# Residual block with S5 and HGRN mixers, convolutional feed-forward and norms

A Trainium2 kernel in Tile, and a series of changes to it. Each change is traced through the code, then its result is given.

The kernel pushes 256 tokens of width 2048 through a normalised input projection, an S5 and an HGRN branch, an output projection, a gated feed-forward with a short convolution, and a final norm. All weight matmuls form one list of steps: `load_step` runs six steps ahead, `split_step` runs two ahead and makes F32R high and low parts, and `st.mm` adds three products per chunk into an `mm` PSUM tile. Epilogues wait in `later` and are emitted one step after their job. The generators `side_s5` and `side_hgrn` are emitted between steps as `credit` allows, or in full when a step names one in `need`. Tile's semaphores order the engines, and the slots of tags such as `u4` (26), `tmp` (6), `rl` (2) and `ax` (2) limit what is live.

## The inputs

The reference program's inputs, by name, type and shape:

~~~text
x: float32 [1, 256, 2048]
ln_mix_g: float32 [1, 2048]
w_in: float32 [1, 2048, 9216]
s5_a_re: float32 [1, 64, 64]
s5_a_im: float32 [1, 64, 64]
s5_log_dt: float32 [1, 64]
s5_b_re: float32 [1, 64, 64, 16]
s5_b_im: float32 [1, 64, 64, 16]
s5_c_re: float32 [1, 64, 16, 64]
s5_c_im: float32 [1, 64, 16, 64]
s5_d: float32 [1, 64, 16]
s5_w_glu: float32 [1, 1024, 1024]
s5_b_glu: float32 [1, 1024]
w_proj_s5: float32 [1, 1024, 2048]
hgrn_lb_logits: float32 [2, 1024]
hgrn_norm_g: float32 [1, 1024]
w_proj_hgrn: float32 [1, 1024, 2048]
w_out: float32 [1, 2048, 2048]
ln_ffn_g: float32 [1, 2048]
w_up: float32 [1, 2048, 11264]
conv_w: float32 [1, 3, 11264]
conv_b: float32 [1, 11264]
w_down: float32 [1, 5632, 2048]
ln_final_g: float32 [2048]
~~~

## The kernel

This version passes the check below. Parts that the changes do not touch are left out, as marked.

~~~python
import math
from contextlib import ExitStack
import numpy as np
import concourse.bass as bass
import concourse.tile as tile
from concourse import mybir
from concourse._compat import with_exitstack
F32 = mybir.dt.float32
F32R = mybir.dt.float32r
I32 = mybir.dt.int32
U8 = mybir.dt.uint8
AF = mybir.ActivationFunctionType
ALU = mybir.AluOpType
P = 128
D = 2048
T = 256
NKC = D // P
WID = 1024
NF = 5632
EPS = 1e-6
S5_MAX_RE = -1e-4
TWO_PI = float(np.nextafter(np.float32(2 * math.pi), np.float32(0)))
HALF_PI = float(np.float32(math.pi / 2))
ROUND = 12582912.0
ROUND12 = 3072.0
C_ID, C_IOTA, C_IOTA16, C_GG, C_CM = 0, 128, 144, 160, 162
C_N = 166
LEVELS = (1, 2, 4, 8, 16, 32, 64)
def _constants():
    f = np.zeros((P, C_N), np.float32)
    f[:, C_ID:C_ID + P] = np.eye(P)
    f[:, C_IOTA:C_IOTA + 16] = np.arange(16)
    f[:, C_IOTA16:C_IOTA16 + 16] = 16 * np.arange(16)
    p = np.arange(P)
    f[:, C_GG] = p < 64
    f[:, C_GG + 1] = p >= 64
    even = (p // 16) % 2 == 0
    f[:, C_CM] = even
    f[:, C_CM + 1] = ~even
    f[:, C_CM + 2] = -1.0 * even
    f[:, C_CM + 3] = -1.0 * ~even
    s, t = np.meshgrid(p, p, indexing="ij")
    m = np.stack([(s // (2 * L) == t // (2 * L)) & ((s // L) % 2 == 0) & ((t // L) % 2 == 1) for L in LEVELS], 1)
    return f, np.ascontiguousarray(m.astype(np.float32))
def _inv_two_pi():
    parts, rest = [], 1.0 / (2.0 * math.pi)
    for _ in range(3):
        e = math.floor(math.log2(rest))
        q = 2.0 ** (e - 11)
        v = math.floor(rest / q) * q
        parts.append(v)
        rest -= v
    return parts
@with_exitstack
def kernel_body(
    ctx: ExitStack,
    tc: tile.TileContext,
    cst_f, cst_m,
    x, ln_mix_g, w_in, a_re, a_im, log_dt, b_re, b_im, c_re, c_im, s5_d, w_glu, b_glu, w_proj_s5,
    lb_logits, norm_g, w_proj_hgrn, w_out, ln_ffn_g, w_up, conv_w, conv_b, w_down, ln_final_g,
    out,
):
    nc = tc.nc
    V, A, G, S, PE = nc.vector, nc.scalar, nc.gpsimd, nc.sync, nc.tensor
    LA = 2
    LOAD_AHEAD = 6
    CREDIT = 1.4
    cst = ctx.enter_context(tc.tile_pool(name="cst", bufs=1))
    wp = ctx.enter_context(tc.tile_pool(name="wp", bufs=1))
    up = ctx.enter_context(tc.tile_pool(name="up", bufs=1))
    tp = ctx.enter_context(tc.tile_pool(name="tp", bufs=1))
    psm = ctx.enter_context(tc.tile_pool(name="psm", bufs=2, space=bass.MemoryType.PSUM))
    psb = ctx.enter_context(tc.tile_pool(name="psb", bufs=1, space=bass.MemoryType.PSUM))
    psx = ctx.enter_context(tc.tile_pool(name="psx", bufs=2, space=bass.MemoryType.PSUM))
    dram = ctx.enter_context(tc.tile_pool(name="dram", bufs=1, space=bass.MemoryType.DRAM))
    N_UNITS = 26
    uid = [0]
    def unit(dt=F32):
        uid[0] += 1
        return up.tile([P, 1024], dt, tag="u4", name=f"u{uid[0]}", bufs=N_UNITS)
    def tmp(dt=F32):
        uid[0] += 1
        return tp.tile([P, 512], dt, tag="tmp", name=f"t{uid[0]}", bufs=6)
    def reload_tile():
        uid[0] += 1
        return tp.tile([P, 512], F32, tag="rl", name=f"rl{uid[0]}", bufs=2)
    def scratch():
        uid[0] += 1
        return dram.tile([P, 512], F32, name=f"d{uid[0]}")
    def axbank():
        uid[0] += 1
        return psx.tile([P, 512], F32, tag="ax", name=f"ax{uid[0]}")
    def v3(t, n):
        return t.rearrange("p (a b) -> p a b", a=n)
    class Chunks:
        def __init__(self, n, dt=F32):
            self.units = [unit(dt) for _ in range(n // 4)]
        def at(self, k, n=1):
            return self.units[k // 4][:, (k % 4) * T:(k % 4 + n) * T]
    cf = cst.tile([P, C_N], F32, name="cf")
    S.dma_start(out=cf, in_=cst_f)
    ident = cf[:, C_ID:C_ID + P]
    x_tok = [[unit() for _ in range(2)] for _ in range(2)]
    for c in range(2):
        for j in range(2):
            for h in range(2):
                S.dma_start(
                    out=x_tok[j][c][:, h * 512:(h + 1) * 512],
                    in_=x[0, j * P:(j + 1) * P, c * 1024 + h * 512:c * 1024 + (h + 1) * 512],
                )
    pack = unit()
    packA, packB = pack[0:104, 0:P], pack[0:64, P:2 * P]
    packC = [pack[0:P if i < 2 else 96, (2 + i) * P:(3 + i) * P] for i in range(3)]
    def rows(ap):
        return ap.rearrange("o (r c) -> (o r) c", c=P)
    A.dma_start(out=packA[0:16, :], in_=rows(ln_mix_g))
    A.dma_start(out=packA[16:32, :], in_=rows(lb_logits))
    G.dma_start(out=packA[32:40, :], in_=s5_d.rearrange("o (r g) c -> (o r) (g c)", g=8))
    G.dma_start(out=packA[40:48, :], in_=rows(b_glu))
    G.dma_start(out=packA[48:56, :], in_=rows(norm_g))
    A.dma_start(out=packA[56:72, :], in_=rows(ln_ffn_g))
    A.dma_start(out=packA[72:104, :], in_=a_re.rearrange("o (q g) p -> (o q) (g p)", g=2))
    A.dma_start(out=packB[0:32, :], in_=a_im.rearrange("o (q g) p -> (o q) (g p)", g=2))
    ldt = pack[0:64, 5 * P:5 * P + 2]
    G.dma_start(out=ldt[32:64, :], in_=log_dt.rearrange("o (q g) -> (o q) g", g=2))
    cw_rows = conv_w.rearrange("o j (r c) -> (o j r) c", c=P)
    G.dma_start(out=packC[0], in_=cw_rows[0:128, :])
    G.dma_start(out=packC[1], in_=cw_rows[128:256, :])
    G.dma_start(out=packC[2][0:8, :], in_=cw_rows[256:264, :])
    G.dma_start(out=packC[2][8:96, :], in_=rows(conv_b))
    masks = cst.tile([P, len(LEVELS), P], U8, name="masks")
    mraw = unit()
    G.dma_start(out=v3(mraw[:, 0:len(LEVELS) * P], len(LEVELS)), in_=cst_m)
    G.tensor_copy(masks, v3(mraw[:, 0:len(LEVELS) * P], len(LEVELS)))
    ones = cst.tile([P, P], F32, name="ones")
    G.memset(ones, 1.0)
    epsc = cst.tile([P, 1], F32, name="epsc")
    G.memset(epsc, EPS)
    halfpi = cst.tile([P, 1], F32, name="halfpi")
    G.memset(halfpi, HALF_PI)
    colA = cst.tile([P, 104], F32, name="colA")
    colB = cst.tile([P, 64], F32, name="colB")
    colC = cst.tile([P, 352], F32, name="colC")
    g_mix = colA[:, 0:16]
    d_col = colA[:, 32:40]
    bglu_col = colA[:, 40:48]
    ng_col = colA[:, 48:56]
    g_ffn = colA[:, 56:72]
    lb_col = cst.tile([P, 8], F32, name="lb_col")
    oml_col = cst.tile([P, 8], F32, name="oml_col")
    def conv_col(j, n):
        return colC[:, j * 88 + n:j * 88 + n + 1]
# ... lines 153 to 155 left out
    jobs = [0]
    def weight_step(src, mm, need=None, extra_load=None):
        st = Step()
        st.src, st.mm, st.need, st.extra_load = src, mm, need, extra_load
        st.after = None
        steps.append(st)
        return st
    def load_step(st):
        uid[0] += 1
        st.w = wp.tile([P, 1024], F32, tag="wr", name=f"wr{uid[0]}", bufs=4)
        S.dma_start(out=v3(st.w, st.src.shape[1]), in_=st.src)
    def split_step(st):
        uid[0] += 1
        st.wh = wp.tile([P, 1024], F32R, tag="wh", name=f"wh{uid[0]}", bufs=LA + 1)
        st.wl = wp.tile([P, 1024], F32R, tag="wl", name=f"wl{uid[0]}", bufs=LA + 1)
        A.copy(st.wh, st.w)
        V.tensor_tensor(out=st.wl, in0=st.w, in1=st.wh.bitcast(F32), op=ALU.subtract)
    def split_pair(hi, lo, src):
        A.copy(hi, src)
        V.tensor_tensor(out=lo, in0=src, in1=hi.bitcast(F32), op=ALU.subtract)
    def new_job():
        jobs[0] += 1
        return jobs[0]
    def mm_bank():
        uid[0] += 1
        return psm.tile([P, 2, 512], F32, tag="mm", name=f"mm{uid[0]}")
    def fm_job(wap, c0, nkc, xs, epi, need=None, extra_load=None):
        job = new_job()
        box = {}
        ng = nkc // 4
        for g in range(ng):
            def mm(st, g=g):
                if g == 0:
                    box["ps"] = mm_bank()
                ps = box["ps"]
                wh, wl = v3(st.wh, 4), v3(st.wl, 4)
                for j in range(2):
                    for k in range(4):
                        kc = 4 * g + k
                        xh, xl = xs(kc)
                        cols = slice(j * P, (j + 1) * P)
                        first, last = kc == 0, kc == nkc - 1
                        PE.matmul(ps[:, j, :T], wh[:, k, cols], xh, start=first, stop=False)
                        PE.matmul(ps[:, j, :T], wh[:, k, cols], xl, start=False, stop=False)
                        PE.matmul(ps[:, j, :T], wl[:, k, cols], xh, start=False, stop=last)
            src = wap[0, g * 512:(g + 1) * 512, c0:c0 + 256].rearrange("(k p) c -> p k c", p=P)
            st = weight_step(src, mm, need(g) if need else None, extra_load if g == 0 else None)
        st.after = (job, lambda: epi(box["ps"]))
        return job
    def tm_job(wap, c0, width, nkc, kper, xs, epi, need=None, extra_load=None):
        job = new_job()
        box = {}
        ng = nkc // kper
        for g in range(ng):
            def mm(st, g=g):
                if g == 0:
                    box["ps"] = mm_bank()
                ps = box["ps"]
                wh, wl = v3(st.wh, kper), v3(st.wl, kper)
                for k in range(kper):
                    kc = kper * g + k
                    xh, xl = xs(kc)
                    first, last = kc == 0, kc == nkc - 1
                    for j in range(2):
                        tok = slice(j * P, (j + 1) * P)
                        o = ps[:, j, :width]
                        PE.matmul(o, xh[:, tok], wh[:, k, :], start=first, stop=False)
                        PE.matmul(o, xl[:, tok], wh[:, k, :], start=False, stop=False)
                        PE.matmul(o, xh[:, tok], wl[:, k, :], start=False, stop=last)
            src = wap[0, g * kper * P:(g + 1) * kper * P, c0:c0 + width].rearrange("(k p) c -> p k c", p=P)
            st = weight_step(src, mm, need(g) if need else None, extra_load if g == 0 else None)
        st.after = (job, lambda: epi(box["ps"]))
        return job
    def rstd_of(dst, ssum, n, scale):
        v = cst.tile([P, n], F32, tag=f"rs_v{n}", name=f"rsv{uid[0]}")
        s = cst.tile([P, n], F32, tag=f"rs_s{n}", name=f"rss{uid[0]}")
        uid[0] += 1
        A.activation(out=s, in_=ssum, func=AF.Sqrt, bias=epsc, scale=scale)
        V.tensor_scalar(out=v, in0=ssum, scalar1=scale, scalar2=EPS, op0=ALU.mult, op1=ALU.add)
        V.reciprocal(out=dst, in_=s)
        V.tensor_tensor(out=s, in0=dst, in1=dst, op=ALU.mult)
        V.tensor_tensor(out=s, in0=s, in1=v, op=ALU.mult)
        V.tensor_scalar(out=s, in0=s, scalar1=-0.5, scalar2=1.5, op0=ALU.mult, op1=ALU.add)
        V.tensor_tensor(out=dst, in0=dst, in1=s, op=ALU.mult)
    def broadcast_rows(dst, r):
        ax = axbank()
        for j in range(2):
            dg = tp.tile([P, P], F32, tag="dg", name=f"dg{uid[0]}", bufs=2)
            uid[0] += 1
            V.tensor_scalar(out=dg, in0=ident, scalar1=r[:, j:j + 1], scalar2=None, op0=ALU.mult)
            PE.matmul(ax[:, j * P:(j + 1) * P], ones, dg, start=True, stop=True)
        V.tensor_copy(dst, ax[:, :T])
    hT_h = wp.tile([P, NKC, T], F32R, tag="actH", name="hT_h")
    hT_l = wp.tile([P, NKC, T], F32R, tag="actL", name="hT_l")
    R_bc = cst.tile([P, T], F32, name="R_bc")
    xT_dram = [scratch() for _ in range(8)]
    def x_phase():
        ss = cst.tile([P, 2, 4], F32, name="ss_x")
        for c in range(2):
            for j in range(2):
                for h in range(2):
                    junk = tmp()
                    A.activation(out=junk, in_=x_tok[j][c][:, h * 512:(h + 1) * 512], func=AF.Square,
                                 accum_out=ss[:, j, 2 * c + h:2 * c + h + 1])
        ssum = cst.tile([P, 2], F32, name="ssum_x")
        V.tensor_reduce(out=ssum, in_=ss, axis=mybir.AxisListType.X, op=ALU.add)
        r = cst.tile([P, 2], F32, name="r_x")
        rstd_of(r, ssum, 2, 1.0 / D)
        broadcast_rows(R_bc, r)
        ax = axbank()
        PE.transpose(ax[:, 0:104], packA, ident[:104, :104])
        V.tensor_copy(colA, ax[:, 0:104])
        for kp in range(8):
            ax = axbank()
            for a in range(2):
                kc = 2 * kp + a
                for j in range(2):
                    PE.transpose(ax[:, a * T + j * P:a * T + (j + 1) * P],
                                 x_tok[j][kc // 8][:, (kc % 8) * P:(kc % 8 + 1) * P], ident)
            xt = tmp()
            A.copy(xt, ax)
            A.dma_start(out=xT_dram[kp], in_=xt)
            h32 = tmp()
            for a in range(2):
                kc = 2 * kp + a
                V.scalar_tensor_tensor(out=h32[:, a * T:(a + 1) * T], in0=ax[:, a * T:(a + 1) * T],
                                       scalar=g_mix[:, kc:kc + 1], in1=R_bc, op0=ALU.mult, op1=ALU.mult)
            split_pair(hT_h[:, 2 * kp:2 * kp + 2, :], hT_l[:, 2 * kp:2 * kp + 2, :], v3(h32, 2))
    def xs_h(kc):
        return hT_h[:, kc, :], hT_l[:, kc, :]
    u_t = Chunks(8)
    act = {}
    def ensure(name, n=8):
        if name not in act:
            act[name] = Chunks(n)
        return act[name]
    def epi_u(p):
        def epi(ps):
            A.copy(v3(u_t.at(2 * p, 2), 2), ps[:, :, :T])
        return epi
    def epi_q(p):
        def epi(ps):
            A.activation(out=v3(ensure("q").at(2 * p, 2), 2), in_=ps[:, :, :T], func=AF.Silu)
        return epi
    def epi_f(p):
        def epi(ps):
            f, k = ensure("f"), ensure("k")
            t1, t2 = tmp(), tmp()
            A.activation(out=v3(t1, 2), in_=ps[:, :, :T], func=AF.Sigmoid)
            A.activation(out=v3(t2, 2), in_=ps[:, :, :T], func=AF.Sigmoid, scale=-1.0)
            for a in range(2):
                n = 2 * p + a
                A.activation(out=f.at(n), in_=t1[:, a * T:(a + 1) * T], func=AF.Identity,
                             scale=oml_col[:, n:n + 1], bias=lb_col[:, n:n + 1])
                A.activation(out=k.at(n), in_=t2[:, a * T:(a + 1) * T], func=AF.Copy, scale=oml_col[:, n:n + 1])
        return epi
    def epi_spill(dst, func):
        def epi(ps):
            t = tmp()
            A.activation(out=v3(t, 2), in_=ps[:, :, :T], func=func)
            A.dma_start(out=dst, in_=t)
        return epi
    def epi_v(p):
        def epi(ps):
            if "v" not in act:
                act["v"] = [unit(), unit()]
            for j in range(2):
                A.copy(act["v"][j][:, p * 256:(p + 1) * 256], ps[:, j, :256])
        return epi
# ... lines 325 to 341 left out
    def sp_tiles():
        store = unit()
        n = [0]
        def new(dt=F32):
            i = n[0]
            n[0] += 1
            assert i < 32
            t = store[:, i * 32:(i + 1) * 32]
            return t if dt == F32 else t.bitcast(dt)
        return new
    def exp_parts(new, xin):
        w = xin.shape[1]
        def nw(dt=F32):
            return new(dt)[:, 0:w]
# ... lines 356 to 370 left out
    def side_s5():
# ... lines 372 to 406 left out
        mag_c = cst.tile([P, 32], F32, name="mag")
# ... lines 408 to 458 left out
        AB = unit()
# ... lines 460 to 473 left out
        BB = unit()
# ... lines 475 to 486 left out
        CT = {}
        for nm, src, col in (("r", c_re, C_CM), ("i", c_im, C_CM + 2)):
# ... lines 489 to 491 left out
            X = unit()
# ... lines 493 to 510 left out
        zmat = [tp.tile([P, 640], F32, tag="zu", name=f"zmat{i}", bufs=3) for i in range(2)]
        for i in range(2):
            G.memset(zmat[i], 0.0)
        def tables(ct):
            w, r = unit(), unit()
            q0 = 4 * ct
            w4 = w.rearrange("p (q i j) -> p q i j", q=4, i=16)
            V.tensor_tensor(out=w4, in0=tabA[:, q0:q0 + 4, :].unsqueeze(3).to_broadcast([P, 4, 16, 16]),
                            in1=tabB[:, q0:q0 + 4, :].unsqueeze(2).to_broadcast([P, 4, 16, 16]), op=ALU.add)
            V.tensor_scalar(out=r, in0=w, scalar1=ROUND, scalar2=ROUND, op0=ALU.add, op1=ALU.subtract)
            V.tensor_tensor(out=w, in0=w, in1=r, op=ALU.subtract)
            sn, cs = unit(), unit()
            A.activation(out=r, in_=w, func=AF.Abs)
            A.activation(out=sn, in_=w, func=AF.Sin, scale=TWO_PI)
            A.activation(out=cs, in_=r, func=AF.Sin, scale=-TWO_PI, bias=halfpi)
            return sn, cs
        def b_place(ct):
            for i, bb in enumerate((bb_r, bb_i)):
                zv = v3(zmat[i], 4)
                for h in range(2):
                    V.tensor_scalar(out=zv[:, :, 16 * h:16 * h + 16], in0=bb[:, 4 * ct:4 * ct + 4, :],
                                    scalar1=cf[:, C_GG + h:C_GG + h + 1], scalar2=None, op0=ALU.mult)
        def b_trans(ct):
            Bh, Bl = unit(F32R), unit(F32R)
            for i in range(2):
                ax = axbank()
                for qq in range(4):
                    PE.transpose(ax[:, qq * P:(qq + 1) * P], zmat[i][:, qq * P:(qq + 1) * P], ident)
                split_pair(Bh[:, i * 512:(i + 1) * 512], Bl[:, i * 512:(i + 1) * 512], ax)
            ul = unit(F32R)
            split_pair(ul[:, 0:T], ul[:, T:2 * T], u_t.at(ct))
            return Bh, Bl, ul
        def b_proj(Bh, Bl, ul, pair):
            bu = psb.tile([P, 2, 512], F32, tag="bu", name=f"bu{uid[0]}")
            uid[0] += 1
            uh, ulo = ul[:, 0:T], ul[:, T:2 * T]
            for a in range(2):
                for i in range(2):
                    qq = 2 * pair + a
                    c = slice(i * 512 + qq * P, i * 512 + (qq + 1) * P)
                    o = bu[:, a, i * T:(i + 1) * T]
                    PE.matmul(o, Bh[:, c], uh, start=True, stop=False)
                    PE.matmul(o, Bh[:, c], ulo, start=False, stop=False)
                    PE.matmul(o, Bl[:, c], uh, start=False, stop=True)
            return bu
        tab = tables(0)
# ... lines 557 to 560 left out
        for ct in range(8):
            rot = []
            sn, cs = tab
            for pair in range(2):
                bu = b_proj(*Bm, pair)
                yield 0.0
                if pair == 1 and ct < 7:
                    b_place(ct + 1)
                    tab = tables(ct + 1)
                    yield 3.2
                b4 = bu.rearrange("p a (c t) -> p a c t", c=2)
                csb = v3(cs, 4)[:, 2 * pair:2 * pair + 2, :].unsqueeze(2).to_broadcast([P, 2, 2, T])
                snb = v3(sn, 4)[:, 2 * pair:2 * pair + 2, :].unsqueeze(2).to_broadcast([P, 2, 2, T])
                m1, m2, m3 = unit(), unit(), unit()
                def f4(t):
                    return t.rearrange("p (a c t) -> p a c t", a=2, c=2)
                V.tensor_tensor(out=f4(m1), in0=b4, in1=csb, op=ALU.mult)
                V.tensor_tensor(out=f4(m2), in0=b4, in1=snb, op=ALU.mult)
                yield 2.3
                V.tensor_tensor(out=f4(m1)[:, :, 0, :], in0=f4(m1)[:, :, 0, :], in1=f4(m2)[:, :, 1, :], op=ALU.add)
                V.tensor_tensor(out=f4(m1)[:, :, 1, :], in0=f4(m1)[:, :, 1, :], in1=f4(m2)[:, :, 0, :],
                                op=ALU.subtract)
                for a in range(2):
                    q = 4 * ct + 2 * pair + a
                    for i in range(2):
                        sl = slice(a * 512 + i * T, a * 512 + (i + 1) * T)
                        V.tensor_tensor_scan(out=m2[:, sl], data0=mag_c[:, q:q + 1].to_broadcast([P, T]),
                                             data1=m1[:, sl], initial=0.0, op0=ALU.mult, op1=ALU.add)
                yield 2.6
                V.tensor_tensor(out=f4(m1), in0=f4(m2), in1=csb, op=ALU.mult)
                V.tensor_tensor(out=f4(m3), in0=f4(m2), in1=snb, op=ALU.mult)
                rot.append((m1, m3))
                yield 2.3
                if pair == 1 and ct < 7:
                    Bm = b_trans(ct + 1)
                    yield 1.6
            ax = axbank()
            terms = ((0, 0, "r"), (0, 1, "i"), (1, 0, "i"), (1, 1, "nr"))
            for ti, (mi, c, nm) in enumerate(terms):
                for qq in range(4):
                    rhs = rot[qq // 2][mi][:, (qq % 2) * 512 + c * T:(qq % 2) * 512 + (c + 1) * T]
                    PE.matmul(ax[32 * qq:32 * qq + 32, 0:T], CT[nm][:, ct * P + 32 * qq:ct * P + 32 * qq + 32], rhs,
                              start=ti == 0, stop=ti == 3)
            yield 0.0
            V.scalar_tensor_tensor(out=u_t.at(ct), in0=u_t.at(ct), scalar=d_col[:, ct:ct + 1], in1=ax[:, 0:T],
                                   op0=ALU.mult, op1=ALU.add)
            if ct % 4 == 3:
                un = u_t.units[ct // 4]
                A.activation(out=un, in_=un, func=AF.Gelu_apprx_tanh)
                zh, zl = unit(F32R), unit(F32R)
                split_pair(zh, zl, un)
                act.setdefault("z", []).append((zh, zl))
                yield 1.5
            yield 0.4
    def side_hgrn():
        q, k, f = act["q"], act["k"], act["f"]
        PM, TM = {}, {}
        for hg in range(2):
            Q, K, F = q.units[hg], k.units[hg], f.units[hg]
            for hp in range(2):
                PM[hg, hp] = unit()
        def pview(hg, hp):
            return PM[hg, hp][:, 0:768].rearrange("p (h x t) -> p h x t", h=2, x=3)
        def scores(hg, hp):
            ax = axbank()
            Qv, Kv = v3(q.units[hg], 4), v3(k.units[hg], 4)
            for a in range(2):
                for j in range(2):
                    h = 2 * hp + a
                    c = (2 * a + j) * P
                    PE.matmul(ax[:, c:c + P], Kv[:, h, j * P:(j + 1) * P], Qv[:, h, j * P:(j + 1) * P],
                              start=True, stop=True)
            return ax.rearrange("p (h x t) -> p h x t", h=2, x=2)
# ... lines 634 to 644 left out
        TS = [unit(), unit()]
# ... lines 646 to 679 left out
        oss = cst.tile([P, 16], F32, name="o_ss")
        o_sb = [unit(), unit()]
        for hg in range(2):
            for hp in range(2):
                ax = axbank()
                Pv = pview(hg, hp)
                for a in range(2):
                    h = 4 * hg + 2 * hp + a
                    hc = slice(h * P, (h + 1) * P)
                    o0, o1 = ax[:, (2 * a) * P:(2 * a + 1) * P], ax[:, (2 * a + 1) * P:(2 * a + 2) * P]
                    PE.matmul(o0, Pv[:, a, 0, :], vt[0][:, hc], start=True, stop=True)
                    PE.matmul(o1, Pv[:, a, 1, :], vt[0][:, hc], start=True, stop=False)
                    PE.matmul(o1, Pv[:, a, 2, :], vt[1][:, hc], start=False, stop=True)
                A.copy(o_sb[hg][:, hp * 512:(hp + 1) * 512], ax)
                junk = tmp()
                for c in range(4):
                    i = 8 * hg + 4 * hp + c
                    A.activation(out=junk[:, c * P:(c + 1) * P], in_=o_sb[hg][:, hp * 512 + c * P:hp * 512 + (c + 1) * P],
                                 func=AF.Square, accum_out=oss[:, i:i + 1])
                yield 0.5
        rs = cst.tile([P, 16], F32, name="o_rs")
        rstd_of(rs, oss, 16, 1.0 / P)
        act["o"] = []
        for hg in range(2):
            for i in range(8):
                c = slice(i * P, (i + 1) * P)
                A.activation(out=o_sb[hg][:, c], in_=o_sb[hg][:, c], func=AF.Copy, scale=rs[:, 8 * hg + i:8 * hg + i + 1])
        yield 1.0
        for hg in range(2):
            oh, ol = unit(F32R), unit(F32R)
            for hp in range(2):
                ax = axbank()
                for c in range(4):
                    PE.transpose(ax[:, c * P:(c + 1) * P], o_sb[hg][:, (4 * hp + c) * P:(4 * hp + c + 1) * P], ident)
                gt = tmp()
                A.dma_start(out=gt, in_=g_dram[2 * hg + hp])
                yield 0.0
                o32 = tmp()
                for a in range(2):
                    h = 4 * hg + 2 * hp + a
                    V.scalar_tensor_tensor(out=o32[:, a * T:(a + 1) * T], in0=ax[:, a * T:(a + 1) * T],
                                           scalar=ng_col[:, h:h + 1], in1=gt[:, a * T:(a + 1) * T],
                                           op0=ALU.mult, op1=ALU.mult)
                split_pair(oh[:, hp * 512:(hp + 1) * 512], ol[:, hp * 512:(hp + 1) * 512], o32)
                yield 1.3
            act["o"].append((oh, ol))
    def pair_of(name):
        def xs(kc):
            hi, lo = act[name][kc // 4]
            c = slice((kc % 4) * T, (kc % 4 + 1) * T)
            return hi[:, c], lo[:, c]
        return xs
    def epi_glu(p):
        def epi(ps):
            if "z2" not in act:
                act["z2"] = [(unit(F32R), unit(F32R)) for _ in range(2)]
            t = tmp()
            for a in range(2):
                A.activation(out=t[:, a * T:(a + 1) * T], in_=ps[:, a, :T], func=AF.Sigmoid,
                             bias=bglu_col[:, 2 * p + a:2 * p + a + 1])
            z2 = tmp()
            V.tensor_tensor(out=z2, in0=t, in1=u_t.at(2 * p, 2), op=ALU.mult)
            hi, lo = act["z2"][p // 2]
            c = slice((p % 2) * 512, (p % 2 + 1) * 512)
            split_pair(hi[:, c], lo[:, c], z2)
        return epi
    glu_jobs = []
    for p in range(4):
        glu_jobs.append(fm_job(w_glu, 256 * p, 8, pair_of("z"), epi_glu(p),
                               need=lambda g: "s5"))
    box = {}
    def load_into(key, src):
        def f():
            box[key] = reload_tile()
            S.dma_start(out=box[key], in_=src)
        return f
    def epi_ps5(p):
        def epi(ps):
            m = ensure("m1", 16)
            V.tensor_tensor(out=v3(m.at(2 * p, 2), 2), in0=ps[:, :, :T], in1=v3(box["gs", p], 2), op=ALU.mult)
        return epi
    def epi_phg(p):
        def epi(ps):
            if "m" not in act:
                act["m"] = [(unit(F32R), unit(F32R)) for _ in range(4)]
            m = act["m1"].at(2 * p, 2)
            t = tmp()
            V.tensor_tensor(out=v3(t, 2), in0=ps[:, :, :T], in1=v3(box["gh", p], 2), op=ALU.mult)
            V.tensor_tensor(out=t, in0=t, in1=m, op=ALU.add)
            hi, lo = act["m"][p // 2]
            c = slice((p % 2) * 512, (p % 2 + 1) * 512)
            split_pair(hi[:, c], lo[:, c], t)
        return epi
# ... lines 773 to 780 left out
    ss2 = cst.tile([P, 2, 8], F32, name="ss2")
    def epi_out(p):
        def epi(ps):
            if p == 0:
                act["gh"] = wp.tile([P, NKC, T], F32R, tag="actH", name="x2g_h")
                act["gl"] = wp.tile([P, NKC, T], F32R, tag="actL", name="x2g_l")
                x2tok.extend([[unit(), unit()] for _ in range(2)])
            x2 = tmp()
            V.tensor_tensor(out=v3(x2, 2), in0=ps[:, :, :T], in1=v3(box["xT", p], 2), op=ALU.add)
            for a in range(2):
                n = 2 * p + a
                xa = x2[:, a * T:(a + 1) * T]
                A.activation(out=act["gh"][:, n, :], in_=xa, func=AF.Copy, scale=g_ffn[:, n:n + 1])
                V.scalar_tensor_tensor(out=act["gl"][:, n, :], in0=xa, scalar=g_ffn[:, n:n + 1],
                                       in1=act["gh"][:, n, :].bitcast(F32), op0=ALU.mult, op1=ALU.subtract)
            def second():
                ax = axbank()
                for j in range(2):
                    for a in range(2):
                        PE.transpose(ax[:, (2 * j + a) * P:(2 * j + a + 1) * P],
                                     x2[:, a * T + j * P:a * T + (j + 1) * P], ident)
                for j in range(2):
                    dst = x2tok[j][p // 4][:, (p % 4) * 256:(p % 4 + 1) * 256]
                    A.copy(dst, ax[:, j * 256:(j + 1) * 256])
                    junk = tmp()
                    A.activation(out=junk[:, 0:256], in_=dst, func=AF.Square, accum_out=ss2[:, j, p:p + 1])
                if p == 7:
                    ssum = cst.tile([P, 2], F32, name="ssum_2")
                    V.tensor_reduce(out=ssum, in_=ss2, axis=mybir.AxisListType.X, op=ALU.add)
                    r = cst.tile([P, 2], F32, name="r_2")
                    rstd_of(r, ssum, 2, 1.0 / D)
                    act["R2"] = cst.tile([P, T], F32, name="R2_bc")
                    broadcast_rows(act["R2"], r)
            return second
        return epi
    out_jobs = []
    for p in range(8):
        out_jobs.append(fm_job(w_out, 256 * p, 16, pair_of("m"), epi_out(p),
                               need=lambda g: ph_jobs[2 * g + 1], extra_load=load_into(("xT", p), xT_dram[p])))
    NUB = 3
    ubufs = []
    ubi = [0]
    gates = {}
    def xs_x2(kc):
        return act["gh"][:, kc, :], act["gl"][:, kc, :]
    def epi_up(p, half):
        def epi(ps):
            if len(ubufs) < NUB:
                ubufs.append(tp.tile([P, 2, 2 + T], F32, tag="zu", name=f"ub{len(ubufs)}", bufs=3))
                G.memset(ubufs[-1][:, :, 0:2], 0.0)
            ub = ubufs[ubi[0] % NUB]
            ubi[0] += 1
            V.tensor_tensor(out=ub[:, :, 2:2 + T], in0=ps[:, :, :T],
                            in1=act["R2"].unsqueeze(1).to_broadcast([P, 2, T]), op=ALU.mult)
            acc = tmp()
            for a in range(2):
                n = half * 44 + 2 * p + a
                av = acc[:, a * T:(a + 1) * T]
                A.activation(out=av, in_=ub[:, a, 0:T], func=AF.Identity, scale=conv_col(0, n), bias=colC[:, 264 + n:265 + n])
                V.scalar_tensor_tensor(out=av, in0=ub[:, a, 1:1 + T], scalar=conv_col(1, n), in1=av, op0=ALU.mult, op1=ALU.add)
                V.scalar_tensor_tensor(out=av, in0=ub[:, a, 2:2 + T], scalar=conv_col(2, n), in1=av, op0=ALU.mult, op1=ALU.add)
            if half == 0:
                A.activation(out=acc, in_=acc, func=AF.Silu)
                gates[p] = acc
            else:
                g = gates.pop(p)
                V.tensor_tensor(out=acc, in0=acc, in1=g, op=ALU.mult)
                if p % 2 == 0:
                    act.setdefault("a", []).append((unit(F32R), unit(F32R)))
                hi, lo = act["a"][p // 2]
                c = slice((p % 2) * 512, (p % 2 + 1) * 512)
                split_pair(hi[:, c], lo[:, c], acc)
        return epi
    up_jobs = []
    for p in range(22):
        for half in range(2):
            j = fm_job(w_up, half * NF + 256 * p, 16, xs_x2, epi_up(p, half), need=lambda g: out_jobs[2 * g + 1])
        up_jobs.append(j)
    ss3 = cst.tile([P, 2, 4], F32, name="ss3")
    gfin = {}
    def load_gfin(b):
        def f():
            gfin[b] = reload_tile()
            S.dma_start(out=gfin[b], in_=ln_final_g[b * 512:(b + 1) * 512].unsqueeze(0).partition_broadcast(P))
        return f
    def epi_down(b):
        def epi(ps):
            for j in range(2):
                xv = x2tok[j][b // 2][:, (b % 2) * 512:(b % 2 + 1) * 512]
                V.tensor_tensor(out=xv, in0=ps[:, j, :], in1=xv, op=ALU.add)
                junk = tmp()
                A.activation(out=junk, in_=xv, func=AF.Square, accum_out=ss3[:, j, b:b + 1])
                V.tensor_tensor(out=xv, in0=xv, in1=gfin[b], op=ALU.mult)
            if b == 3:
                ssum = cst.tile([P, 2], F32, name="ssum_3")
                V.tensor_reduce(out=ssum, in_=ss3, axis=mybir.AxisListType.X, op=ALU.add)
                r = cst.tile([P, 2], F32, name="r_3")
                rstd_of(r, ssum, 2, 1.0 / D)
                for c in range(2):
                    for j in range(2):
                        xv = x2tok[j][c]
                        if j == 0:
                            V.tensor_scalar(out=xv, in0=xv, scalar1=r[:, j:j + 1], scalar2=None, op0=ALU.mult)
                        else:
                            A.activation(out=xv, in_=xv, func=AF.Copy, scale=r[:, j:j + 1])
                        (S if j == 0 else A).dma_start(out=out[0, j * P:(j + 1) * P, c * 1024:(c + 1) * 1024], in_=xv)
# ... lines 887 to 891 left out
    done = set()
    def run_later(upto=None, i=None):
        while later:
            due, job, fn = later[0]
            if not ((upto is not None and job <= upto) or (i is not None and due <= i)):
                break
            later.pop(0)
            nxt = fn()
            if nxt is not None:
                later.append((due + 1, job, nxt))
                later.sort(key=lambda e: (e[0], e[1]))
    sides = [["s5", side_s5, None], ["hgrn", side_hgrn, None]]
    credit = [0.0]
    U_DONE = 16
    HG_READY = 96
    def side_run(i, force=None):
        while sides:
            name, fn, gen = sides[0]
            if force is None and credit[0] <= 0:
                return
            if force is not None and force in done:
                return
            if name == "hgrn" and force is None and i < HG_READY:
                credit[0] = 0.0
                return
            if gen is None:
                gen = sides[0][2] = fn()
            try:
                credit[0] -= next(gen)
            except StopIteration:
                done.add(name)
                sides.pop(0)
    for i in range(min(LOAD_AHEAD, len(steps))):
        load_step(steps[i])
    x_phase()
    for i in range(LA):
        split_step(steps[i])
    for i, st in enumerate(steps):
        if i + LOAD_AHEAD < len(steps):
            load_step(steps[i + LOAD_AHEAD])
        if i + LA < len(steps):
            split_step(steps[i + LA])
        run_later(i=i)
        if isinstance(st.need, str):
            if st.need not in done:
                side_run(i, force=st.need)
        elif st.need is not None:
            run_later(upto=st.need)
        if st.extra_load is not None:
            st.extra_load()
        st.mm(st)
        if st.after is not None:
            job, fn = st.after
            later.append((i + 1, job, fn))
        if i >= U_DONE or not sides or sides[0][0] != "s5":
            credit[0] = min(credit[0] + CREDIT, 6.0)
            side_run(i)
    run_later(i=len(steps) + 10)
_INS = ['x', 'ln_mix_g', 'w_in', 's5_a_re', 's5_a_im', 's5_log_dt', 's5_b_re', 's5_b_im', 's5_c_re', 's5_c_im',
        's5_d', 's5_w_glu', 's5_b_glu', 'w_proj_s5', 'hgrn_lb_logits', 'hgrn_norm_g', 'w_proj_hgrn',
        'w_out', 'ln_ffn_g', 'w_up', 'conv_w', 'conv_b', 'w_down', 'ln_final_g']
_OUTS = [((1, 256, 2048), 'float32')]
def kernel(**inputs):
# ... lines 955 to 961 left out
    cf, cm = _constants()
    named = [("cst_f", cf), ("cst_m", cm)] + [(name, _np.ascontiguousarray(inputs[name])) for name in _INS]
    for name, a in named:
        arrays[f"in_{name}_dram"] = a
        args.append(nc.dram_tensor(f"in_{name}_dram", a.shape, _mybir.dt.from_np(a.dtype), kind="ExternalInput").ap())
    for i, (shape, dtype) in enumerate(_OUTS):
        dt = _mybir.dt.from_np(_np.dtype(dtype))
        args.append(nc.dram_tensor(f"out_{i}_dram", shape, dt, kind="ExternalOutput").ap())
    with _tile.TileContext(nc) as tc:
        kernel_body(tc, *args)
    r = _run(nc, [arrays], core_ids=[0])
    got = tuple(r.results[0][f"out_{i}_dram"] for i in range(len(_OUTS)))
    return got[0]
~~~

## The check

Each version is built for the chip and then run in the instruction-level simulator with its race detector on. The run must end, and the outputs must be finite and agree with the reference within bounds. A version can fail by a data race (a PSUM bank conflict among them), a semaphore race, a deadlock, NaN or inf, wrong values, a read of memory that it has not written, or a refusal by the build. The simulator fills memory that was never written with NaN and refuses most reads of bytes that still belong to an earlier tile. Tile gives a tile its slot at its first write; tiles of one tag take their slots in the order in which the code first writes them, while other ready work may be reordered; a deadlock over slots is found when the kernel is built.

## Change 1, to the kernel above

~~~diff
--- before.py
+++ after.py
@@ -588,8 +588,8 @@
                                              data1=m1[:, sl], initial=0.0, op0=ALU.mult, op1=ALU.add)
                 yield 2.6
                 V.tensor_tensor(out=f4(m1), in0=f4(m2), in1=csb, op=ALU.mult)
-                V.tensor_tensor(out=f4(m3), in0=f4(m2), in1=snb, op=ALU.mult)
-                rot.append((m1, m3))
+                V.tensor_tensor(out=f4(m2), in0=f4(m2), in1=snb, op=ALU.mult)
+                rot.append((m1, m2))
                 yield 2.3
                 if pair == 1 and ct < 7:
                     Bm = b_trans(ct + 1)
@@ -826,7 +826,7 @@
     def epi_up(p, half):
         def epi(ps):
             if len(ubufs) < NUB:
-                ubufs.append(tp.tile([P, 2, 2 + T], F32, tag="zu", name=f"ub{len(ubufs)}", bufs=3))
+                ubufs.append(tp.tile([P, 2, 2 + T], F32, tag="zu", name=f"ub{len(ubufs)}", bufs=NUB))
                 G.memset(ubufs[-1][:, :, 0:2], 0.0)
             ub = ubufs[ubi[0] % NUB]
             ubi[0] += 1
~~~

The change multiplies `m2` by `snb` in place, appends `(m1, m2)` to `rot` instead of `(m1, m3)`, and writes the `zu` buffer count as `NUB`. Two things are to be checked: whether the product into `m1` has read all of `m2` before `m2` is overwritten, and whether `m3`, still requested from `unit()` but no longer written, leaves the `u4` slots in a state the build accepts.

`V.tensor_tensor(out=f4(m1), in0=f4(m2), in1=csb, op=ALU.mult)` and the in-place product are emitted back to back on VectorE, with no `yield` between. That queue is strictly first-in first-out, and Tile records the write-after-read on `m2`, so the sine product follows the cosine product's reads. In the sine product `out` and `in0` are the same pattern `f4(m2)`. The Trainium skill's VectorE page gives `tensor_tensor` only a 1x program and a 16-bit 2x_1P program, so fp32 streams one element at a time and each is read before its place is written. `rot` then supplies sine products for the terms with `mi` 1, and nothing writes that `m2` again before the matmuls.

`m3` is only named by `unit()`. A tile takes its slot at its first write, and no instruction writes `m3`, so it holds none of the 26. Each pair now writes two `u4` tiles, both released by the matmuls into `ax`. `NUB` is 3 when `epi_up` runs, the count `zmat` uses for `zu`.

Verdict: it passes the check.

Result: the version passed the check.

## Change 2, to the kernel above

~~~diff
--- before.py
+++ after.py
@@ -41,7 +41,7 @@
     f[:, C_CM + 3] = -1.0 * ~even
     s, t = np.meshgrid(p, p, indexing="ij")
     m = np.stack([(s // (2 * L) == t // (2 * L)) & ((s // L) % 2 == 0) & ((t // L) % 2 == 1) for L in LEVELS], 1)
-    return f, np.ascontiguousarray(m.astype(np.float32))
+    return f, np.ascontiguousarray(m.astype(np.uint8))
 def _inv_two_pi():
     parts, rest = [], 1.0 / (2.0 * math.pi)
     for _ in range(3):
@@ -129,9 +129,7 @@
     G.dma_start(out=packC[2][0:8, :], in_=cw_rows[256:264, :])
     G.dma_start(out=packC[2][8:96, :], in_=rows(conv_b))
     masks = cst.tile([P, len(LEVELS), P], U8, name="masks")
-    mraw = unit()
-    G.dma_start(out=v3(mraw[:, 0:len(LEVELS) * P], len(LEVELS)), in_=cst_m)
-    G.tensor_copy(masks, v3(mraw[:, 0:len(LEVELS) * P], len(LEVELS)))
+    G.dma_start(out=masks, in_=cst_m)
     ones = cst.tile([P, P], F32, name="ones")
     G.memset(ones, 1.0)
     epsc = cst.tile([P, 1], F32, name="epsc")
@@ -164,6 +162,8 @@
         uid[0] += 1
         st.w = wp.tile([P, 1024], F32, tag="wr", name=f"wr{uid[0]}", bufs=4)
         S.dma_start(out=v3(st.w, st.src.shape[1]), in_=st.src)
+        if st.extra_load is not None:
+            st.extra_load()
     def split_step(st):
         uid[0] += 1
         st.wh = wp.tile([P, 1024], F32R, tag="wh", name=f"wh{uid[0]}", bufs=LA + 1)
@@ -711,7 +711,7 @@
                 ax = axbank()
                 for c in range(4):
                     PE.transpose(ax[:, c * P:(c + 1) * P], o_sb[hg][:, (4 * hp + c) * P:(4 * hp + c + 1) * P], ident)
-                gt = tmp()
+                gt = reload_tile()
                 A.dma_start(out=gt, in_=g_dram[2 * hg + hp])
                 yield 0.0
                 o32 = tmp()
@@ -937,8 +937,6 @@
                 side_run(i, force=st.need)
         elif st.need is not None:
             run_later(upto=st.need)
-        if st.extra_load is not None:
-            st.extra_load()
         st.mm(st)
         if st.after is not None:
             job, fn = st.after
~~~

The change loads `masks` directly as bytes, moves each `extra_load` from just before `st.mm` into `load_step`, and takes `gt` from `reload_tile`. Two things are to be checked: whether every DRAM scratch tile has been written in code order before its earlier reload reads it, and whether the two `rl` slots can be freed in first-write order when `side_hgrn` fills `gt` among the hoisted loads.

`x_phase` stores every `xT_dram[kp]` before the step loop, and the 4 x 2 = 8 steps of `glu_jobs` separate the `epi_spill` stores from a load hoisted by `LOAD_AHEAD = 6`. The scratch reads find written data. `masks` is uint8 on both sides, so its DMA casts nothing.

`epi_phg(p)` reads `box["gh", p]`, so that `rl` tile is held until the job multiplying `act["o"]` has run. `act["o"]` has eight chunks, which makes two steps per job and one load in the first. At the first such step `i`, `load_step(steps[i + LOAD_AHEAD])` stands before `side_run(i, force=st.need)`. The loads for `p` 0 to 3 are therefore ahead of the `gt` tiles that this forced run emits.

Loads 0 and 1 fill both slots. Load 2 waits for `epi_phg(0)`, which waits for matmuls on `act["o"]`, which wait for `o32`, which waits for `gt`. `gt` stands behind load 2 in the order of `rl`, with no slot free. Both `ax` banks hold transposes awaiting `gt`, and the circle is closed.

Verdict: it deadlocks.

Result: the version deadlocked.

~~~text
DeadlockException: Deadlock detected!
Tile wh772_7044 (needed by I-7046, InstTensorCopy from kernel.py::171) is waiting for a slot of tag 'wh' of pool 'wp' (bufs=3); all of that tag's slots are held by wh722_6710, wh725_6745, wh730_6789.
Tile rl721_6708 (needed by I-6709, InstDMACopy from kernel.py::754) is waiting for a slot of tag 'rl' of pool 'tp' (bufs=2); all of that tag's slots are held by rl705_6550, rl713_6629.
Tile wr771_7042 (needed by I-7043, InstDMACopy from kernel.py::164) is waiting for a slot of tag 'wr' of pool 'wp' (bufs=4); all of that tag's slots are held by wr718_6673, wr720_6706, wr724_6743, wr728_6785.
Tile ax764_6993 (needed by I-6994, InstMatmult from kernel.py::713) is waiting for a slot of tag 'ax' of pool 'psx' (bufs=2); all of that tag's slots are held by ax756_6967, ax759_6979.
[cut]
~~~

## Change 3, to the kernel above

~~~diff
--- before.py
+++ after.py
@@ -41,7 +41,7 @@
     f[:, C_CM + 3] = -1.0 * ~even
     s, t = np.meshgrid(p, p, indexing="ij")
     m = np.stack([(s // (2 * L) == t // (2 * L)) & ((s // L) % 2 == 0) & ((t // L) % 2 == 1) for L in LEVELS], 1)
-    return f, np.ascontiguousarray(m.astype(np.float32))
+    return f, np.ascontiguousarray(m.astype(np.uint8))
 def _inv_two_pi():
     parts, rest = [], 1.0 / (2.0 * math.pi)
     for _ in range(3):
@@ -129,9 +129,7 @@
     G.dma_start(out=packC[2][0:8, :], in_=cw_rows[256:264, :])
     G.dma_start(out=packC[2][8:96, :], in_=rows(conv_b))
     masks = cst.tile([P, len(LEVELS), P], U8, name="masks")
-    mraw = unit()
-    G.dma_start(out=v3(mraw[:, 0:len(LEVELS) * P], len(LEVELS)), in_=cst_m)
-    G.tensor_copy(masks, v3(mraw[:, 0:len(LEVELS) * P], len(LEVELS)))
+    G.dma_start(out=masks, in_=cst_m)
     ones = cst.tile([P, P], F32, name="ones")
     G.memset(ones, 1.0)
     epsc = cst.tile([P, 1], F32, name="epsc")
@@ -164,6 +162,8 @@
         uid[0] += 1
         st.w = wp.tile([P, 1024], F32, tag="wr", name=f"wr{uid[0]}", bufs=4)
         S.dma_start(out=v3(st.w, st.src.shape[1]), in_=st.src)
+        if st.extra_load is not None:
+            st.extra_load()
     def split_step(st):
         uid[0] += 1
         st.wh = wp.tile([P, 1024], F32R, tag="wh", name=f"wh{uid[0]}", bufs=LA + 1)
@@ -711,7 +711,7 @@
                 ax = axbank()
                 for c in range(4):
                     PE.transpose(ax[:, c * P:(c + 1) * P], o_sb[hg][:, (4 * hp + c) * P:(4 * hp + c + 1) * P], ident)
-                gt = tmp()
+                gt = reload_tile()
                 A.dma_start(out=gt, in_=g_dram[2 * hg + hp])
                 yield 0.0
                 o32 = tmp()
~~~

The change loads `masks` directly as bytes, adds an `extra_load` call in `load_step` while keeping the one before `st.mm`, and takes `gt` from `reload_tile`. Two things are to be checked: whether the two `rl` slots are freed in first-write order for the repeated loads and `gt`, and whether the tile that `box` or `gfin` names when an epilogue runs holds that job's data.

Each reload is now emitted twice. The call in `load_step` sets `box[key]`; the call before `st.mm` replaces it with a new tile. No instruction reads the first tile, so its slot returns when its DMA ends. The second tile is read by its job's epilogue, and `run_later(i=i)` emits that epilogue before the next job's `st.extra_load()`. `gt` is read by `o32` directly after `yield 0.0`, which subtracts nothing from `credit`, so `side_run` continues without a pause. At any first write in `rl`, at most one other tile has reads still to come in the code: the second load of the one job whose epilogue is not yet emitted. With two slots, one can always be freed by instructions already emitted.

An epilogue looks up `box` or `gfin` when it runs, after its job's last step. By then the second call, made in the job's first step, has set the key, and keys differ per job. Both calls use the same `src`, so the named tile holds that job's data; the hoisted call also reads it after its stores, as `x_phase` precedes the loop and the eight `glu_jobs` steps exceed `LOAD_AHEAD`. The `masks` DMA moves 7 x 128 bytes per partition, uint8 to uint8.

Verdict: it passes the check.

Result: the version passed the check.

## Change 4, to the kernel above

~~~diff
--- before.py
+++ after.py
@@ -136,6 +136,8 @@
     G.memset(ones, 1.0)
     epsc = cst.tile([P, 1], F32, name="epsc")
     G.memset(epsc, EPS)
+    roundc = cst.tile([P, 1], F32, name="roundc")
+    G.memset(roundc, ROUND)
     halfpi = cst.tile([P, 1], F32, name="halfpi")
     G.memset(halfpi, HALF_PI)
     colA = cst.tile([P, 104], F32, name="colA")
@@ -212,13 +214,13 @@
                     box["ps"] = mm_bank()
                 ps = box["ps"]
                 wh, wl = v3(st.wh, kper), v3(st.wl, kper)
-                for k in range(kper):
-                    kc = kper * g + k
-                    xh, xl = xs(kc)
-                    first, last = kc == 0, kc == nkc - 1
-                    for j in range(2):
-                        tok = slice(j * P, (j + 1) * P)
-                        o = ps[:, j, :width]
+                for j in range(2):
+                    tok = slice(j * P, (j + 1) * P)
+                    o = ps[:, j, :width]
+                    for k in range(kper):
+                        kc = kper * g + k
+                        xh, xl = xs(kc)
+                        first, last = kc == 0, kc == nkc - 1
                         PE.matmul(o, xh[:, tok], wh[:, k, :], start=first, stop=False)
                         PE.matmul(o, xl[:, tok], wh[:, k, :], start=False, stop=False)
                         PE.matmul(o, xh[:, tok], wl[:, k, :], start=False, stop=last)
~~~

The change adds a memset constant `roundc` and makes the token half `j` the outer loop and `k` the inner loop in `tm_job`. Two things are to be checked: whether each `ps[:, j, :width]` accumulates in its own bank, with `start` only on its first matmul across all steps, and whether `roundc`, written but read nowhere in the printed code, is accepted by the build.

`mm_bank` returns `[P, 2, 512]` in F32, so each `ps[:, j, :]` is 512 x 4 = 2048 bytes, one whole PSUM bank. For a fixed `j` the new loops still visit `k` upward, with the same three matmuls each, and the steps `g` are emitted in order. `first` is true only for `kc == 0`, so each bank receives `start=True` once, on its first matmul, and `stop` on its last. The skill's PSUM page states that such a first matmul clears written-bits only in the bank it writes. Starting half 1 after half 0 has accumulated therefore leaves half 0's bits alone. The tags take 2 x 2 banks for `mm`, 2 for `bu` and 2 for `ax`, eight in all, so no other group shares these banks.

`roundc` is a `[P, 1]` tile of `cst`, four bytes per partition, padded to 32. Its only access is `G.memset(roundc, ROUND)`, which depends on nothing and releases nothing that others await. It has its own tag in `cst`, so no tile competes for its slot.

Verdict: it passes the check.

Result: the version passed the check.

## Change 5, on top of change 3

~~~diff
--- before.py
+++ after.py
@@ -121,7 +121,7 @@
     A.dma_start(out=packA[56:72, :], in_=rows(ln_ffn_g))
     A.dma_start(out=packA[72:104, :], in_=a_re.rearrange("o (q g) p -> (o q) (g p)", g=2))
     A.dma_start(out=packB[0:32, :], in_=a_im.rearrange("o (q g) p -> (o q) (g p)", g=2))
-    ldt = pack[0:64, 5 * P:5 * P + 2]
+    ldt = cst.tile([64, 2], F32, name="ldt")
     G.dma_start(out=ldt[32:64, :], in_=log_dt.rearrange("o (q g) -> (o q) g", g=2))
     cw_rows = conv_w.rearrange("o j (r c) -> (o j r) c", c=P)
     G.dma_start(out=packC[0], in_=cw_rows[0:128, :])
@@ -711,7 +711,7 @@
                 ax = axbank()
                 for c in range(4):
                     PE.transpose(ax[:, c * P:(c + 1) * P], o_sb[hg][:, (4 * hp + c) * P:(4 * hp + c + 1) * P], ident)
-                gt = reload_tile()
+                gt = tmp()
                 A.dma_start(out=gt, in_=g_dram[2 * hg + hp])
                 yield 0.0
                 o32 = tmp()
~~~

The change gives `ldt` its own `[64, 2]` tile in `cst` instead of a slice of `pack`, and takes `gt` from `tmp` instead of `reload_tile`. Two things are to be checked: whether every read of `ldt` stays within rows 32 to 63, which its DMA writes, and whether `gt` can hold one of the six `tmp` slots across the `yield` without blocking later first writes.

In the version it starts from, `ldt` was `pack[0:64, 5 * P:5 * P + 2]`, columns 640 and 641. `packA`, `packB` and the three `packC` slices cover columns 0 to 639, so those two columns were written only by the `log_dt` DMA, in rows 32 to 63. The new `[64, 2]` tile has the same shape, starts at the same partition, and receives the same DMA into `ldt[32:64, :]`. Every index into `ldt` therefore meets the same written and unwritten rows as in the version it starts from. In `cst` the tile has its own slot, 8 bytes per partition padded to 32.

`gt` is one `tmp` tile, read by the two `V.scalar_tensor_tensor` instructions that write `o32`. Between lies `yield 0.0`, which leaves `credit` unchanged, so `side_run` continues at once and the next `tmp` written is `o32`. These two are held together, two of six slots. `o32` needs only the `ax` transposes, `ng_col` and `gt`, all emitted earlier, so both slots return without any later `tmp` tile.

Verdict: it passes the check.

Result: the version passed the check.
